# A change to a kernel

A Trainium2 kernel in raw Bass for eight cores. Each change is traced through the code before it is run; then its result is given, and at the end why.

## The inputs

From the reference program:

~~~python
D_MODEL = 1024
BATCH = 1
SEQ = 4096
DEPTH = 1
GRID_W = 64
CTX_LEN = 256
D_MIX = D_MODEL
D_A = D_MIX // 2
D_B = D_MIX - D_A
CHUNK = 128
SGU_GROUPS = 4
SGU_CH = D_A // SGU_GROUPS
NA_HEAD_DIM = 64
NA_HEADS = D_B // NA_HEAD_DIM
WIN_R = 8
WIN_C = 16
D_IN = 3 * D_A + 4 * D_B
BRANCH_WIDTHS = (D_A, D_A, D_A, D_B, D_B, D_B, D_B)
SPLIT_POINTS = tuple(int(s) for s in np.cumsum(BRANCH_WIDTHS)[:-1])
KV_START = 3 * D_A + D_B
KV_END = 3 * D_A + 3 * D_B
EPS = 1e-6
NEG_INF = -1e30
kernel_name = "hybrid_sgu_natten_prefix_block"
_drawn_inputs = setup_inputs
def setup_inputs(seed: int = 0) -> dict:
    key = jax.random.key(seed)
    ks = jax.random.split(key, 16)
    f32 = jnp.float32
    nrm = lambda k, shape: jax.random.normal(k, shape, dtype=f32)
    return {
        "x": nrm(ks[0], (BATCH, SEQ, D_MODEL)),
        "c": nrm(ks[1], (BATCH, D_MODEL)),
        "ctx": nrm(ks[2], (BATCH, CTX_LEN, D_MODEL)),
        "c_ctx": nrm(ks[3], (D_MODEL,)),
        "w_ada": nrm(ks[4], (DEPTH, D_MODEL, 3 * D_MODEL)) * (0.5 * D_MODEL ** -0.5),
        "b_ada": nrm(ks[5], (DEPTH, 3 * D_MODEL)) * 0.02,
        "norm_g": 1.0 + 0.02 * nrm(ks[6], (DEPTH, D_MODEL)),
        "w_in": nrm(ks[7], (DEPTH, D_MODEL, D_IN)) * D_MODEL ** -0.5,
        "sgu_norm_g": 1.0 + 0.02 * nrm(ks[8], (DEPTH, D_A)),
        "w_spatial": nrm(ks[9], (DEPTH, SGU_GROUPS, CHUNK, CHUNK)) * CHUNK ** -0.5,
        "b_spatial": nrm(ks[10], (DEPTH, SGU_GROUPS, CHUNK)) * 0.02,
        "q_norm_g": 1.0 + 0.02 * nrm(ks[11], (DEPTH, NA_HEAD_DIM)),
        "k_norm_g": 1.0 + 0.02 * nrm(ks[12], (DEPTH, NA_HEAD_DIM)),
        "rpb": nrm(ks[13], (DEPTH, NA_HEADS, 2 * WIN_R - 1, 2 * WIN_C - 1)) * 0.02,
        "w_out": nrm(ks[14], (DEPTH, D_MIX, D_MODEL)) * D_MIX ** -0.5,
    }
def setup_inputs(seed=0):
    import zlib
    import numpy as np
    out = dict(_drawn_inputs(seed))
    spreads = {}
    factors = {'ctx': 5.773,
     'b_ada': 6.379,
     'norm_g': 8.0,
     'sgu_norm_g': 8.0,
     'b_spatial': 8.0,
     'q_norm_g': 8.0,
     'k_norm_g': 8.0,
     'rpb': 8.0}
    for name, (base, spread) in spreads.items():
        noise = np.random.default_rng([zlib.crc32(name.encode()), seed]).standard_normal(out[name].shape)
        drawn = base * np.exp(spread * noise) if base else spread * noise
        out[name] = __import__('jax').numpy.asarray(drawn.astype(out[name].dtype))
    for name, factor in factors.items():
        out[name] = (out[name] * factor).astype(out[name].dtype)
    return out
~~~

## The kernel

This version passes the check below. Parts that the changes do not touch are left out, as marked.

~~~python
from contextlib import ExitStack
import numpy as np
import concourse.bass as bass
from concourse import mybir
F32 = mybir.dt.float32
F32R = mybir.dt.float32r
ACT = mybir.ActivationFunctionType
ALU = mybir.AluOpType
AX = mybir.AxisListType
CORES = 8
P = 128
D = 1024
KT = D // P
SEQ, CTX = 4096, 256
DA = 512
GROUPS = 4
H, DH = 8, 64
GW = 64
ROWS = SEQ // GW // CORES
OWN = ROWS * GW
OT = OWN // P
WR, WC = 8, 16
RPR, RPC = 2 * WR - 1, 2 * WC - 1
SLOTS = 2 * ROWS
LT = SLOTS * GW // P
TILES = LT + CTX // P
GR, HC = 4, 32
NG = OWN // P
KR, KC = GR + WR - 1, HC + WC // 2
LAT = KR * KC
KEYS = LAT + CTX
CR = 3
CHUNKS = [(r * KC, min(CR, KR - r) * KC) for r in range(0, KR, CR)] + [(LAT, P), (LAT + P, P)]
LC = len(CHUNKS) - 2
TR = KR + GR - 1
# ... lines 36 to 41 left out
FIRST = OT
LATE = FIRST - 1
# ... lines 44 to 48 left out
PRING = 4
SRING, AHEAD = 3, 3
V_STORES = 4
# ... lines 52 to 59 stand in the diff
COL_BANKS, TOK_BANKS = (0, 1, 2, 3), (4, 5, 6, 7)
B_SCORE = (2, 0)
B_PT, B_O = 4, (6, 7)
# ... lines 63 to 69 left out
def v_bank(t):
    return FIRST_V[t] if t < LATE else (6 if t % 2 else 0)
def key_turns(t, job):
    late = [(LATE, "v"), (FIRST, "k"), (FIRST, "v"), (FIRST + 1, "k"), (FIRST + 1, "v")]
# ... lines 74 to 76 left out
def build_program(nc):
# ... lines 78 to 83 left out
    wmod_d = inp("w_mod", [KT, P, 2 * D])
# ... lines 85 to 88 left out
    sgu_d = inp("sgu_norm_g", [1, DA])
    rpb_d = inp("rpb_rows", [NG // 2, H * TR * TW])
    mask_d = inp("mask", [NG, P, LAT])
    y_d = nc.dram_tensor("y", [OWN, D], F32, kind="ExternalOutput").ap()
    v_d = nc.dram_tensor("v_rows", [2, SLOTS, KC, DA], F32, kind="Internal").ap()
    table_d = nc.dram_tensor("bias_tables", [NG, HC, H * TR, KC], F32, kind="Internal").ap()
    es = ExitStack()
    def sb(name, shape, dt=F32, stack=es):
        return stack.enter_context(nc.sbuf_tensor(name, shape, dt))
    def overlay(name, *stages):
        made, most = [], 0
        for stage in stages:
            with ExitStack() as here:
                made.append([sb(n, s, dt, here) for n, s, dt in stage])
            most = max(most, sum(int(np.prod(s[1:])) for _, s, _ in stage))
        sb(name, [P, most])
        return made
    def sem(name):
# ... lines 107 to 117 stand in the diff
    v_sumsq, v_meansq, v_rstd = (sb(n, [P, OT, GROUPS]) for n in ("v_sumsq", "v_meansq", "v_rstd"))
    least, den, rden_col = sb("least", [P, SRING]), sb("den", [P, 2, H]), sb("rden_col", [P, H])
    bias, mask = [sb(f"bias{i}", [P, KEYS]) for i in range(BRING)], [sb(f"mask{i}", [P, LAT]) for i in range(2)]
    w_a = sb("w_a", [P, KT, 2, DA], F32R)
    raw = [sb(f"w_raw{i}", [P, DA]) for i in range(RAW)]
# ... lines 123 to 131 stand in the diff
        [(f"x_res{i}", [P, D], F32) for i in range(OT)] + [(f"result{i}", [P, DA], F32) for i in range(4)])
# ... lines 133 to 147 stand in the diff
        [("spread_pad", [P, OT * DA], F32), ("gate_cond", [P, D], F32), ("gate_tanh", [P, D], F32),
         ("branch_pad", [P, 2 * OWN], F32), ("w_gate0", [P, D], F32), ("w_gate1", [P, D], F32)],
        [("v_gate", [P, OT, DA], F32), ("mixed", [P, GROUPS, OWN], F32)]
        + [(f"branch{c}", [P, OWN], F32) for c in range(GROUPS)],
        [(f"v_win{i}", [P, DA], F32) for i in range(LC)]
        + [("p_T0", [P, len(CHUNKS), P], F32), ("p_T1", [P, len(CHUNKS), P], F32)]
# ... lines 154 to 160 stand in the diff
    p_T, v_win, rden = attending[LC:LC + 2], (attending[:LC], attending[LC + 2:LC + 2 + LC]), attending[-1]
    (junk,), (ws_T, bs_bc, sgu_bc), late_p_T = overlay(
        "at_spatial", [("junk", [P, D], F32)],
        [("ws_T", [P, GROUPS, P], F32), ("bs_bc", [P, GROUPS, P], F32), ("sgu_bc", [P, DA], F32)],
        [(f"p_T{i}", [P, len(CHUNKS), P], F32) for i in (2, 3)])
    p_T = (*late_p_T, *p_T)
    banks = es.enter_context(nc.psum_tensor("banks", [P, 8, DA], F32))
    bank_pairs = banks[:].rearrange("p b c -> p (b c)")
# ... lines 169 to 171 left out
    wmod_in = [sem(f"w_mod_in{i}") for i in range(3)]
# ... lines 173 to 176 left out
    vwin_in = [[sem(f"v_win_in{i}_{j}") for j in range(LC)] for i in range(2)]
    bias_in = [sem(f"bias_in{i}") for i in range(BRING)]
# ... lines 179 to 189 stand in the diff
    columns_in, rstd_spread = sem("x_columns_in"), sem("x_rstd_spread")
    x_turned, x_taken_act, x_taken_dve = sem("x_turned"), sem("x_taken_act"), sem("x_taken_dve")
# ... lines 192 to 206 left out
        sem(n) for n in ("gate_tanhed", "gate_cond_ready", "gate_used", "gate_summed",
                         "gate_spread", "gate_made"))
# ... lines 209 to 216 left out
    def w_slot(n):
        if n < NKV:
            return (w_b if n % 2 else w_a)[:, n // 2]
        return w_a[:, n % KT]
    def x_place(t):
        return {2: x_third, 3: x_fourth}.get(t, x_t[t % 2])
# ... lines 223 to 226 left out
    def taken(t, half):
        if t < 2:
            return x_taken_act, 2 * t + half + 1
        return (x_taken_dve, t - 1) if half else (x_taken_act, t + 3)
    def x_square_count(t):
        return t + 1 - (t >= 1) - (t >= 3)
    def normed_place(t):
        return (normed_first, normed_second, x_third, x_fourth)[t]
    def split_count(n):
# ... lines 236 to 241 stand in the diff
        ks = slice(4 * half, 4 * half + 4)
        return s_hi[t % 2][:, ks], s_lo[t % 2][:, ks]
    def three_products(bank, left, right, first, last):
        nc.tensor.matmul(bank, left[0], right[0], start=first, stop=False)
        nc.tensor.matmul(bank, left[0], right[1], start=False, stop=False)
        return nc.tensor.matmul(bank, left[1], right[0], start=False, stop=last)
    def sides(parity):
        return (slice(0, DH), slice(DH, P))[::1 - 2 * parity]
    def key_places(t, parity):
        rows, others = sides(parity)
        at = SLOT_OF[t] * GW if t < LT else SLOTS * GW + (t - LT) * P
        hi, lo = (k_T[side, parity:H:2, at:at + P] for side in (rows, others))
        return banks[rows, turn_bank(t)].rearrange("p (h c) -> p h c", h=H // 2), rows, hi, lo
    def query_piece(t, parity, row):
        rows, _ = sides(parity)
        groups, at = slice(t // 2 * 2, t // 2 * 2 + 2), slice(2 * (t % 2) + row, P, GR)
        src = banks[rows, TOK_BANKS[t]].rearrange("p (h r b c) -> p h r b c", h=H // 2, r=2, b=2)[:, :, row]
        return src, rows, *(q[rows, part, parity:H:2, groups, at] for part in range(2))
    def group_tokens(ap, g):
        rg, half = divmod(g, 2)
        rows = ap[:, :, rg * GR * GW:(rg + 1) * GR * GW].rearrange("p a (r c) -> p a r c", c=GW)
        return rows[:, :, :, half * HC:(half + 1) * HC]
    with es, nc.Block() as block:
        @block.sync
        def _(sp):
            def load_x(t):
                if t >= FIRST + 2:
                    sp.wait_ge(x_squared, x_square_count(t - 2))
                elif t >= FIRST:
                    sp.wait_ge(*x_norm_count(t - FIRST))
                sp.dma_start(x_place(t)[:], x_d[t]).then_inc(x_arrived(t)[0], 16)
            def load_columns(t):
                if t == FIRST:
                    sp.wait_ge(x_turned, 2)
                else:
                    sp.wait_ge(h_made, h_seq(t, 0))
# ... lines 278 to 286 stand in the diff
                sp.dma_start(raw[n % RAW][:], w_d[n]).then_inc(raw_in[n % RAW], 16)
            def store_v(t):
# ... lines 289 to 292 left out
                        sp.dma_start(v_d[half, SLOT_OF[t] + r], v_sb[t % 2][at:at + KC, :]).then_inc(v_out[t % 2], 16)
            sp.dma_start(cols[:], cols_d).then_inc(cols_in, 16)
# ... lines 295 to 308 stand in the diff
            load_x(FIRST + 2)
            load_columns(FIRST + 1)
            for t in range(LATE):
                store_v(t)
            for t in range(LATE, TILES):
# ... lines 314 to 317 left out
                if t < LT:
                    store_v(t)
                if t - LATE < NG:
                    g = t - LATE
# ... lines 322 to 326 left out
            sp.dma_start(bs_bc[:].rearrange("p g c -> p (g c)"), bs_d.to_broadcast([P, GROUPS * P])
                         ).then_inc(spatial_in, 16)
            sp.dma_start(sgu_bc[:], sgu_d.to_broadcast([P, DA])).then_inc(spatial_in, 16)
# ... lines 330 to 332 left out
            sp.dma_start(gate_cond[:], cond_d.to_broadcast([P, D])).then_inc(gate_cond_in, 16)
            for b in range(2):
                sp.wait_ge(v_out[b], V_STORES * 16 * LT // 2)
            def load_gate(k):
                if k >= 2:
                    sp.wait_ge(gate_used, k - 1)
                sp.dma_start(w_gate[k % 2][:], wgate_d[k]).then_inc(wgate_in[k % 2], 16)
            def copy_queries(parity, part):
                sp.wait_ge(turned_split, TILES + OT)
                rows, others = sides(parity)
# ... lines 343 to 345 left out
            def load_values(g, j):
# ... lines 347 to 354 left out
                rows = slice(GR * rg + CR * j, GR * rg + min(CR * (j + 1), KR))
                sp.dma_start(v_win[g % 2][j][0:CHUNKS[j][1], :], v_d[half, rows].rearrange("r c d -> (r c) d")
                             ).then_inc(vwin_in[g % 2][j], 16)
            def load_bias(t):
# ... lines 359 to 361 left out
                rows = bass.AP(table_d.tensor, (g * HC * H * TR + h * TR + GR - 1) * KC,
# ... lines 363 to 392 left out
            for t in range(BRING, ITEMS):
# ... lines 394 to 403 left out
                if 2 * H <= t < 2 * H + RAW:
                    load_w(NIN + KT + t - 2 * H)
# ... lines 406 to 408 left out
            for n in range(NIN + KT + RAW, NW):
                load_w(n)
            for r in range(2 * OT):
                i, half = divmod(r, 2)
                sp.wait_ge(result_ready, r + 1)
                sp.dma_start(y_d[i * P:(i + 1) * P, half * DA:(half + 1) * DA], result[r % 4][:]
# ... lines 415 to 418 left out
        def _(pool):
            nc.gpsimd.memset(ident[:], 0.0).then_inc(ident_cleared, 1)
            nc.gpsimd.memset(minus_half[:], -0.5).then_inc(half_ready, 1)
# ... lines 422 to 427 stand in the diff
            def root_x(t):
                pool.wait_ge(x_meaned, t + 1)
                nc.gpsimd.tensor_tensor(x_rstd[:, t:t + 1], x_meansq[:, t:t + 1], minus_half[:, 0:1],
                                        ALU.pow).then_inc(x_rooted, 1)
            def root_heads(i):
                pool.wait_ge(meaned, i + 1)
# ... lines 434 to 454 stand in the diff
                if t + 2 < TILES:
                    root_x(t + 2)
                root_heads(t)
            def split_w(n):
                pool.wait_ge(w_hi, n + 1)
                w = w_slot(n)
                nc.gpsimd.tensor_tensor(w[:, 1, :], raw[n % RAW][:], w[:, 0, :].bitcast(F32), ALU.subtract
                                        ).then_inc(w_split_pool, 1)
            for t in range(OT):
                root_heads(TILES + t)
            for n in POOL_SPLITS:
                split_w(n)
# ... lines 467 to 478 left out
            for c in range(GROUPS):
                pool.wait_ge(ga_silued, c + 1)
                pool.wait_ge(branch_used, GROUPS)
                nc.gpsimd.tensor_tensor(branch[c][:], branch[c][:], mixed[:, c, :], ALU.mult
# ... lines 483 to 485 left out
        @block.tensor
        def _(pe):
# ... lines 488 to 496 stand in the diff
                    last = nc.tensor.transpose(banks[:, B_X[t][half], k * P:(k + 1) * P],
                                               normed_place(t)[:, at:at + P], ident[:])
# ... lines 499 to 507 stand in the diff
            def tile_product(t, bank, weights, k):
                rows = slice(t * P, (t + 1) * P) if t < OT else slice(0, P)
                left = ((act_hi, act_lo) if t < OT else (s_hi[t % 2], s_lo[t % 2]))
                return three_products(banks[:, bank], [a[:, k, rows] for a in left],
                                      [weights[:, k, 0, :], weights[:, k, 1, :]], k == 0, k == KT - 1)
            def turn_heads(i, bank):
                pe.wait_ge(qk_normed, i + 1)
                for k in range(H // 2):
                    at = slice(k * P, (k + 1) * P)
                    last = nc.tensor.transpose(banks[:, bank, at], qkn[i % 2][:, at], ident[:])
                last.then_inc(turned, 1)
            def turn_keys(t):
                if t < 2:
                    pe.wait_ge(v_copied, t + 2)
                elif t == 2:
                    pe.wait_ge(qk_normed, FIRST)
                else:
# ... lines 525 to 542 stand in the diff
                for weights, first_banks, done in ((w_a, FIRST_K, k_done), (w_b, FIRST_V, v_done)):
                    for t, bank in enumerate(first_banks):
# ... lines 545 to 550 stand in the diff
                pe.wait_ge(qk_normed, t - 1 if t >= FIRST + 2 else FIRST_K.index(k_bank(t)) + 1)
                for k in range(KT):
                    last = tile_product(t, k_bank(t), w_a, k)
                last.then_inc(k_done, 1)
                if key_turns(t, "k") is not None:
                    turn_keys(key_turns(t, "k"))
            def values(t):
                if t == FIRST:
                    pe.wait_ge(qk_normed, FIRST_K.index(v_bank(t)) + 1)
                else:
                    pe.wait_ge(v_copied, 1 if t == LATE else t - 1)
# ... lines 562 to 564 left out
                if key_turns(t, "v") is not None:
                    turn_keys(key_turns(t, "v"))
            values(LATE)
# ... lines 568 to 591 left out
            def queries_free(t):
                if t == 0:
                    pe.wait_ge(h_made, h_seq(TILES - 1, 1) + 1)
                if t in (1, 3):
                    pe.wait_ge(qk_normed, LT + 1 + t // 2)
# ... lines 597 to 692 left out
            def out_products(i, half, second):
                rows = slice(i * P, (i + 1) * P)
# ... lines 695 to 745 left out
        def _(act):
            def round_w(n):
# ... lines 748 to 754 left out
                elif n >= NKV:
                    act.wait_ge(k_done, TILES)
                nc.scalar.activation(w_slot(n)[:, 0, :], raw[n % RAW][:], ACT.Copy).then_inc(w_hi, 1)
            def square_x(t):
                act.wait_ge(*x_arrived(t))
                if t >= 2:
                    act.wait_ge(x_squared, x_square_count(t) - 1)
                nc.scalar.activation(junk[:], x_place(t)[:], ACT.Square, accum_out=x_sumsq[:, t:t + 1]
                                     ).then_inc(x_squared, 1)
            def norm_x(t):
# ... lines 765 to 782 stand in the diff
                                     banks[:, B_X[t][half]].rearrange("p (k c) -> p k c", k=4), ACT.Copy
                                     ).then_inc(x_taken_act, 1)
            def make_first_h(j):
                act.wait_ge(cols_made, j + 1)
                if j == 0:
                    for half in range(2):
                        act.wait_ge(*taken(FIRST - 1, half))
                if j >= 2:
                    act.wait_ge(h_split, j - 1)
                nc.scalar.activation(hf[j % 2][:, 0:FIRST * P], xn_T[:, j, :], ACT.Identity, scale=a_col[:, 0, j:j + 1],
                                     bias=b_col[:, 0, j:j + 1]).then_inc(h_made, 1)
                act.wait_ge(h_made, j + 1)
                nc.scalar.activation(act_hi[:, j, 0:FIRST * P], hf[j % 2][:, 0:FIRST * P], ACT.Copy
                                     ).then_inc(h_rounded, 1)
            def round_h(t, half):
                s = h_seq(t, half)
# ... lines 799 to 806 stand in the diff
                                                bias=b_col[:, int(t >= LT), j:j + 1])
                last.then_inc(h_rounded, 1)
            def square_heads(i):
# ... lines 810 to 817 left out
                nc.scalar.activation(squares[:], banks[:, bank], ACT.Square).then_inc(squared, 1)
            def copy_v(t):
                act.wait_ge(v_done, t + 1)
                if 2 <= t < LT:
                    act.wait_ge(v_out[t % 2], V_STORES * 16 * (t // 2))
                nc.scalar.activation(v_sb[t % 2][:] if t < LT else v_ctx[:, t - LT, :], banks[:, v_bank(t)],
                                     ACT.Copy).then_inc(v_copied, 1)
            def round_keys(t):
                act.wait_ge(turned, t + 1)
                for parity in range(2):
                    src, rows, hi, _ = key_places(t, parity)
                    nc.scalar.activation(hi, src, ACT.Identity, scale=cols[rows, C_GK:C_GK + 1]).then_inc(turned_hi, 1)
            def round_queries(t):
                act.wait_ge(turned, TILES + t + 1)
                for parity in range(2):
                    for row in range(2):
                        src, rows, hi, _ = query_piece(t, parity, row)
                        last = nc.scalar.activation(hi, src, ACT.Identity, scale=gq[rows])
# ... lines 836 to 842 stand in the diff
            take_x(0, 0)
            norm_x(3)
# ... lines 845 to 866 stand in the diff
            copy_v(0)
            for half in range(2):
                round_h(FIRST, half)
# ... lines 870 to 877 stand in the diff
            for half in range(2):
                round_h(FIRST + 1, half)
            for t in range(FIRST, TILES):
# ... lines 881 to 883 left out
                if t + 2 < TILES:
                    square_x(t + 2)
                square_heads(t)
                if key_turns(t, "k") is not None:
# ... lines 888 to 892 left out
                if key_turns(t, "v") is not None:
# ... lines 894 to 898 left out
            nc.scalar.activation(gate_tanh[:], gate_cond[:], ACT.Tanh, scale=0.5).then_inc(gate_tanhed, 1)
# ... lines 900 to 910 left out
            for c in range(GROUPS):
                act.wait_ge(gb_done, c + 1)
                nc.scalar.activation(sg_T[:, c, :], banks[:, COL_BANKS[c]], ACT.Tanh, scale=0.5).then_inc(gb_tanhed, 1)
# ... lines 914 to 918 left out
            for t in range(OT):
                act.wait_ge(va_done, t + 1)
                nc.scalar.activation(v_gate[:, t, :], banks[:, TOK_BANKS[t]], ACT.Gelu).then_inc(va_gelued, 1)
# ... lines 922 to 926 left out
                for g in range(GROUPS):
                    at = slice(g * P, (g + 1) * P)
                    last = nc.scalar.activation(squares[:, at], v_gate[:, t, at], ACT.Square,
                                                accum_out=v_sumsq[:, t, g:g + 1])
# ... lines 931 to 936 left out
            for c in range(GROUPS):
                act.wait_ge(ua_done, c + 1)
                act.wait_ge(mix_biased, OT)
                nc.scalar.activation(branch[c][:], banks[:, COL_BANKS[c]], ACT.Gelu).then_inc(ua_gelued, 1)
# ... lines 941 to 952 left out
            def copy_probs(t):
# ... lines 954 to 958 left out
                rows = CHUNKS[0][1]
# ... lines 960 to 967 left out
            def round_outa(c):
                act.wait_ge(outa_made, c + 1)
                act.wait_ge(ga_done, GROUPS)
                nc.scalar.activation(act_hi[:, c, :], branch[c][:], ACT.Copy).then_inc(outa_rounded, 1)
# ... lines 972 to 999 left out
        def _(dve):
            def split_w(n):
                dve.wait_ge(w_hi, n + 1)
                w = w_slot(n)
                nc.vector.tensor_tensor(w[:, 1, :], raw[n % RAW][:], w[:, 0, :].bitcast(F32), ALU.subtract
                                        ).then_inc(w_split, 1)
            def mean_x(t):
                if t in (1, 3):
                    dve.wait_ge(x_squared_dve, 1 + t // 2)
                else:
                    dve.wait_ge(x_squared, x_square_count(t))
                nc.vector.tensor_scalar(x_meansq[:, t:t + 1], x_sumsq[:, t:t + 1], 1.0 / D, EPS,
                                        ALU.mult, ALU.add).then_inc(x_meaned, 1)
            def take_x(t):
                dve.wait_ge(x_turned, 2 * t + 2)
                nc.vector.tensor_copy(xn_T[:, 4:KT, t * P:(t + 1) * P],
                                      banks[:, B_X[t][1]].rearrange("p (k c) -> p k c", k=4)).then_inc(x_taken_dve, 1)
# ... lines 1017 to 1037 left out
            def sum_heads(i):
# ... lines 1039 to 1046 left out
                nc.vector.tensor_scalar(h_meansq[:, i % 2], h_sumsq[:, i % 2], 1.0 / DH, EPS, ALU.mult, ALU.add).then_inc(meaned, 1)
            def norm_heads(i):
# ... lines 1049 to 1052 left out
                nc.vector.tensor_tensor(
                    qkn[i % 2][:].rearrange("p (h d) -> p h d", h=H), banks[:, bank].rearrange("p (h d) -> p h d", h=H),
                    h_rstd[:, i % 2].unsqueeze(2).to_broadcast([P, H, DH]), ALU.mult).then_inc(qk_normed, 1)
            def split_keys(t):
                for parity in range(2):
                    src, rows, hi, lo = key_places(t, parity)
                    dve.wait_ge(turned_hi, 2 * t + parity + 1)
                    last = nc.vector.scalar_tensor_tensor(
                        out=lo, in0=src, scalar=cols[rows, C_GK:C_GK + 1], in1=hi.bitcast(F32),
                        op0=ALU.mult, op1=ALU.subtract)
                last.then_inc(turned_split, 1)
            def split_queries(t):
                for parity in range(2):
                    dve.wait_ge(turned_hi, 2 * (TILES + t) + parity + 1)
                    for row in range(2):
                        src, rows, hi, lo = query_piece(t, parity, row)
                        for b in range(2):
                            last = nc.vector.scalar_tensor_tensor(
# ... lines 1071 to 1102 stand in the diff
                                    ).then_inc(consts_ready, 1)
# ... lines 1104 to 1141 stand in the diff
            for half in range(2):
                modulate(FIRST, half)
            sum_heads(1)
# ... lines 1145 to 1149 left out
            for half in range(2):
                modulate(FIRST + 1, half)
            split_keys(0)
# ... lines 1153 to 1160 stand in the diff
                if t + 1 < TILES:
                    for half in range(2):
                        split_h(t + 1, half)
                if t + 2 < TILES:
                    mean_x(t + 2)
                sum_heads(t)
                if key_turns(t, "k") is not None:
# ... lines 1168 to 1180 stand in the diff
                        split_w(NKV + k)
                if key_turns(t, "v") is not None:
                    split_keys(key_turns(t, "v"))
            split_keys(TILES - 1)
            for k in range(4, KT):
                split_w(NKV + k)
            dve.wait_ge(gate_tanhed, 1)
            nc.vector.scalar_tensor_tensor(out=gate_cond[:], in0=gate_tanh[:], scalar=1.0, in1=gate_cond[:],
                                           op0=ALU.add, op1=ALU.mult).then_inc(gate_cond_ready, 1)
            dve.wait_ge(gate_cond_ready, 1)
            def sum_gate(k):
                dve.wait_ge(wgate_in[k % 2], 16 * (k // 2 + 1))
                nc.vector.tensor_tensor_reduce(
                    out=w_gate[k % 2][:], in0=w_gate[k % 2][:], in1=gate_cond[:], scale=0.5, scalar=0.0,
                    op0=ALU.mult, op1=ALU.add, accum_out=gate_col[:, k:k + 1]).then_inc(gate_used, 1)
            for k in range(HALF):
                split_w(NKV + KT + k)
# ... lines 1198 to 1252 left out
            for t in range(OT):
                dve.wait_ge(mix_done, t + 1)
                nc.vector.tensor_tensor(mixed[:, :, t * P:(t + 1) * P],
                                        banks[:, TOK_BANKS[t]].rearrange("p (g c) -> p g c", g=GROUPS), bs_bc[:],
                                        ALU.add).then_inc(mix_biased, 1)
# ... lines 1258 to 1260 left out
            for c in range(GROUPS):
                dve.wait_ge(ua_gelued, c + 1)
                nc.vector.scalar_tensor_tensor(out=mixed[:, c, :], in0=branch[c][:], scalar=0.5,
                                               in1=mixed[:, c, :], op0=ALU.mult, op1=ALU.mult).then_inc(branch_used, 1)
            split_w(n + HALF)
            dve.wait_ge(gate_spread, 1)
            nc.vector.tensor_copy(gate_bc[:], bank_pairs[:, 0:D]).then_inc(gate_made, 1)
# ... lines 1268 to 1322 left out
            def scale_gate(g):
                dve.wait_ge(recip_turned, g + 1)
                gate = group_tokens(sg_T[:], g)
                nc.vector.tensor_tensor(gate, by_group(B_O[1 - g % 2]), gate, ALU.mult).then_inc(gate_scaled, 1)
            def gate_outputs(g):
# ... lines 1328 to 1330 left out
                nc.vector.tensor_tensor(out, by_group(B_O[g % 2]), out, ALU.mult).then_inc(outb_made, 1)
# ... lines 1332 to 1371 left out
def window_masks(core):
    rows = SEQ // GW
# ... lines 1374 to 1390 left out
    return masks.reshape(NG, P, LAT)
def kernel(x, c, ctx, c_ctx, w_ada, b_ada, norm_g, w_in, sgu_norm_g, w_spatial, b_spatial, q_norm_g, k_norm_g, rpb,
# ... lines 1393 to 1396 left out
    x2, ctx2 = f(x)[0].reshape(SEQ // GW, GW, D), f(ctx)[0].reshape(CTX // P, P, D)
    column = lambda v: f(v).reshape(-1, P).T
    cond = f(c).reshape(1, D)
    b = f(b_ada)[0]
    both = lambda v: np.tile(f(v)[0], 2)[:, None]
    cols = np.concatenate([column(f(norm_g)[0]), column(b[:D]), column(b[D:2 * D]), column(b[2 * D:]),
# ... lines 1403 to 1409 stand in the diff
    weights = np.concatenate([np.stack([k_b, v_b], axis=1).reshape(2 * KT, P, DA), q_b, g_b, v_a, u_a, g_a, out])
    shared = {
        "cols": cols, "cond": cond, "w_mod": w_mod, "w_gate": w_gate, "weights": weights,
        "w_spatial_t": f(w_spatial)[0].transpose(2, 0, 1).reshape(P, GROUPS * P),
        "b_spatial": f(b_spatial)[0].reshape(1, GROUPS * P), "sgu_norm_g": f(sgu_norm_g),
# ... lines 1415 to 1418 left out
    for core in range(CORES):
        slots = [SLOT_OF[t] + r for t in range(LT) for r in range(2)]
        tiles = x2[[grid_row(core, s) for s in slots]].reshape(LT, P, D)
        rows = np.concatenate([tiles, ctx2])
        table_rows = [list(range(TR)) for _ in range(NG // 2)]
        if core == 0:
            table_rows[0][:GR] = range(RPR - GR, RPR)
        in_maps.append({
            **shared, "x_rows": rows, "x_columns": rows[FIRST:].reshape(-1, P, KT, P).transpose(0, 3, 2, 1), "mask": window_masks(core),
            "rpb_rows": np.stack([padded[:, picked] for picked in table_rows]).reshape(NG // 2, H * TR * TW)})
# ... lines 1429 to 1433 left out
~~~

## The check

Each version is built for the chip and then run in the instruction-level simulator with its race detector on. The run must end, and the outputs must be finite and agree with the reference within bounds. A version can fail by a data race, a semaphore race, a deadlock, NaN or inf, wrong values, a read of memory that it has not written, or a refusal by the build. The simulator fills memory that was never written with NaN and refuses most reads of bytes that still belong to an earlier tile.

## Change 1, to the kernel above

~~~diff
--- before.py
+++ after.py
@@ -52,8 +52,8 @@
 NKV, NIN, NW = 2 * KT, 7 * KT, 9 * KT
 C_NORM, C_SHIFT, C_SCALE, C_GATE, C_COND, C_GQ, C_GK, NCOL = (*(i * KT for i in range(5)), 6 * KT, 6 * KT + 1, 6 * KT + 2)
 SLOT_OF = [GR + 2 * i for i in range(OT)] + [0, 2, GR + ROWS, GR + ROWS + 2]
-B_COND = (2, 6)
-B_X = ((4, 1), (0, 5), (2, 3), (4, 1))
+B_MOD, QUADS = 4, 4
+B_X = ((7, 1), (0, 5), (2, 3), (6, 1))
 B_RSTD = 4
 B_TURN = (1, 2, 3)
 FIRST_K, FIRST_V = (7, 5, 0, 1), (6, 2, 3)
@@ -107,11 +107,11 @@
         return es.enter_context(nc.semaphore(name))
     ident = sb("ident", [P, P])
     cols = sb("cols_sb", [P, NCOL])
-    mods, gate_col = sb("mods", [P, 2, 2, KT]), sb("gate_col", [P, KT])
+    gate_col = sb("gate_col", [P, KT])
     scale1 = sb("scale1", [P, KT])
-    cond_tanh, cond_col = sb("cond_tanh", [P, 2 * KT]), sb("cond_col", [P, 2 * KT])
+    cond_tanh, pick = sb("cond_tanh", [P, 2 * KT]), sb("pick", [P, 2])
     gq = sb("gq_scaled", [P, 1])
-    a_col, b_col, scaled = (sb(n, [P, 2, KT]) for n in ("a_col", "b_col", "scaled"))
+    a_col, b_col = (sb(n, [P, 2, KT]) for n in ("a_col", "b_col"))
     minus_half = sb("minus_half", [P, 16])
     x_sumsq, x_meansq, x_rstd = (sb(n, [P, TILES]) for n in ("x_sumsq", "x_meansq", "x_rstd"))
     h_sumsq, h_meansq, h_rstd = (sb(n, [P, 2, H]) for n in ("h_sumsq", "h_meansq", "h_rstd"))
@@ -123,9 +123,9 @@
     act_hi, act_lo = sb("act_hi", [P, KT, OWN], F32R), sb("act_lo", [P, KT, OWN], F32R)
     v_ctx = sb("v_ctx", [P, CTX // P, DA])
     gate_bc = sb("gate_bc", [P, D])
-    weighted = gate_bc
+    square_out = gate_bc
     (*w_mod, xn_T), (k_T,) = overlay(
-        "at_keys", [(f"w_mod{i}", [P, 2, D], F32) for i in range(3)] + [("xn_T", [P, KT, FIRST * P], F32)],
+        "at_keys", [(f"w_mod{i}", [P, KT, 2 * P], F32) for i in range(3)] + [("xn_T", [P, KT, FIRST * P], F32)],
         [("k_T", [P, H, SLOTS * GW + CTX], F32R)])
     (w_b,), (q,), out_bufs = overlay(
         "at_queries", [("w_b", [P, KT, 2, DA], F32R)], [("q", [P, 2, H, NG, P], F32R)],
@@ -133,15 +133,15 @@
     x_res, result = out_bufs[:OT], out_bufs[OT:]
     x_t, (sg_T,) = overlay("at_silu", [(f"x_t{i}", [P, D], F32) for i in range(2)],
                            [("silu_gT", [P, GROUPS, OWN], F32)])
-    (cond_latent, cond_context), (qkn0, qkn1, _, squares), at_scores = overlay(
-        "at_scores", [("cond_latent", [P, D], F32), ("cond_context", [P, D], F32)],
+    (cond_st, *mod_part), (qkn0, qkn1, _, squares), at_scores = overlay(
+        "at_scores", [("cond_st", [P, KT, P // QUADS], F32)] + [(f"mod_part{i}", [P, 2 * P], F32) for i in range(2)],
         [("qkn0", [P, DA], F32), ("qkn1", [P, DA], F32), ("context_pad", [P, D], F32), ("squares", [P, DA], F32)],
         [(f"scores{i}", [P, KEYS], F32) for i in range(SRING)])
-    cond, qkn, scores = (cond_latent, cond_context), (qkn0, qkn1), at_scores
-    (normed_first, _, x_third, weighted0, normed_second, weighted1, x_fourth), streaming, spreading, gating, attending = overlay(
+    qkn, scores = (qkn0, qkn1), at_scores
+    (normed_first, _, x_third, _, normed_second, _, x_fourth), streaming, spreading, gating, attending = overlay(
         "at_stream",
         [("normed_first", [P, D], F32), ("start_pad", [P, D], F32)]
-        + [(n, [P, D], F32) for n in ("x_third", "weighted_context0", "normed_second", "weighted_context1", "x_fourth")],
+        + [(n, [P, D], F32) for n in ("x_third", "second_pad", "normed_second", "third_pad", "x_fourth")],
         [("x_cols", [P, KT, P], F32), ("hf0", [P, GROUPS * P], F32), ("hf1", [P, GROUPS * P], F32)]
         + [(n, [P, KT, P], F32R) for n in ("s_hi0", "s_hi1", "s_lo0", "s_lo1")]
         + [("v_sb0", [P, DA], F32), ("v_sb1", [P, DA], F32)],
@@ -154,7 +154,6 @@
         + [(f"v_win{LC + i}", [P, DA], F32) for i in range(LC)]
         + [("stream_pad", [P, DA], F32), ("rden", [P, DA], F32)])
     x_cols, hf0, hf1, s_hi0, s_hi1, s_lo0, s_lo1, v_sb0, v_sb1 = streaming
-    weighted_context = (weighted0, weighted1)
     hf, s_hi, s_lo, v_sb = (hf0, hf1), (s_hi0, s_hi1), (s_lo0, s_lo1), (v_sb0, v_sb1)
     gate_cond, gate_tanh, w_gate = spreading[1], spreading[2], spreading[4:6]
     v_gate, mixed, branch = gating[0], gating[1], gating[2:]
@@ -179,11 +178,10 @@
     mask_in = [sem(f"mask_in{i}") for i in range(2)]
     xres_in, y_out = sem("x_res_in"), [sem(f"y_out{i}") for i in range(4)]
     ident_cleared, ident_ready, half_ready = sem("ident_cleared"), sem("ident_ready"), sem("half_ready")
-    consts_ready, cond_tanhed, cond_made, cond_spread = (
-        sem("consts_ready"), sem("cond_tanhed"), sem("cond_made"), sem("cond_spread"))
-    cond_ready, context_cond_ready = sem("cond_ready"), sem("context_cond_ready")
-    mods_ready, cols_made = sem("mods_ready"), sem("cols_made")
-    context_weighted, context_mods, context_cols = sem("context_weighted"), sem("context_mods"), sem("context_cols")
+    consts_ready, cond_tanhed, cond_cleared, cond_made, picked, pick_made = (
+        sem(n) for n in ("consts_ready", "cond_tanhed", "cond_cleared", "cond_made", "picked", "pick_made"))
+    mods_summed, mods_taken, mods_turned, cols_made = (
+        sem(n) for n in ("mods_summed", "mods_taken", "mods_turned", "cols_made"))
     w_hi, w_split, w_split_pool, w_used = sem("w_hi"), sem("w_split"), sem("w_split_pool"), sem("w_used")
     x_squared, x_meaned, x_rooted, x_normed = sem("x_squared"), sem("x_meaned"), sem("x_rooted"), sem("x_normed")
     x_squared_dve, x1_normed = sem("x_squared_dve"), sem("x1_normed")
@@ -236,6 +234,7 @@
         if n in POOL_SPLITS:
             return w_split_pool, n - POOL_SPLITS.start + 1
         return w_split, n + 1 - (len(POOL_SPLITS) if n >= POOL_SPLITS.stop else 0)
+    mod_places = banks[:, B_MOD, 2 * P:2 * P + 2], banks[:, B_MOD, 2 * P + 2:2 * P + 4]
     def h_seq(t, half):
         return KT + 2 * (t - FIRST) + half
     def h_parts(t, half):
@@ -278,9 +277,8 @@
                 sp.dma_start(x_cols[:], x_cols_d[t - FIRST]).then_inc(columns_in, 16)
             def load_mod(j):
                 if j >= 3:
-                    sp.wait_ge(mods_ready, 2 * (j - 2))
-                    sp.wait_ge(context_weighted, 2 * (j - 2))
-                sp.dma_start(w_mod[j % 3][:].rearrange("p s d -> p (s d)"), wmod_d[j]).then_inc(wmod_in[j % 3], 16)
+                    sp.wait_ge(mods_summed, j - 2)
+                sp.dma_start(w_mod[j % 3][:].rearrange("p k c -> p (k c)"), wmod_d[j]).then_inc(wmod_in[j % 3], 16)
             def load_w(n):
                 if n >= RAW:
                     sp.wait_ge(*split_count(n - RAW))
@@ -295,14 +293,12 @@
             for t in range(FIRST):
                 load_x(t)
             load_mod(0)
-            load_w(0)
-            load_w(1)
             load_mod(1)
-            for j in range(1, KT):
+            for j in range(KT):
                 load_w(2 * j)
                 load_w(2 * j + 1)
-                if j + 1 < KT:
-                    load_mod(j + 1)
+                if j + 2 < KT:
+                    load_mod(j + 2)
             load_x(FIRST)
             load_columns(FIRST)
             load_x(FIRST + 1)
@@ -422,6 +418,7 @@
             pool.wait_ge(ident_cleared, 1)
             nc.gpsimd.affine_select(out=ident[:], in_=ident[:], compare_op=ALU.not_equal, fill=1.0, base=0,
                                     pattern=[[-1, P]], channel_multiplier=1).then_inc(ident_ready, 1)
+            nc.gpsimd.memset(cond_st[:], 0.0).then_inc(cond_cleared, 1)
             pool.wait_ge(half_ready, 1)
             for b in range(BRING):
                 nc.gpsimd.memset(bias[b][:, LAT:KEYS], 0.0).then_inc(bias_cleared, 1)
@@ -434,21 +431,10 @@
                 if i >= 2:
                     pool.wait_ge(qk_normed, i - 1)
                 nc.gpsimd.tensor_tensor(h_rstd[:, i % 2], h_meansq[:, i % 2], minus_half[:, 0:H], ALU.pow).then_inc(rooted, 1)
-            def weigh_context(j):
-                if j == 0:
-                    pool.wait_ge(context_cond_ready, 1)
-                pool.wait_ge(wmod_in[j % 3], 16 * (j // 3 + 1))
-                for s in range(2):
-                    if j:
-                        pool.wait_ge(context_mods, 2 * j + s - 1)
-                    nc.gpsimd.tensor_tensor(weighted_context[s][:], w_mod[j % 3][:, s, :], cond[1][:], ALU.mult
-                                            ).then_inc(context_weighted, 1)
             for t in range(FIRST):
                 root_x(t)
-            for j in range(KT):
-                weigh_context(j)
-                if j >= KT - 2:
-                    root_x(FIRST + j + 2 - KT)
+            for t in range(FIRST, FIRST + 2):
+                root_x(t)
             for i in range(FIRST):
                 root_heads(i)
             for t in range(FIRST, TILES):
@@ -488,9 +474,7 @@
             def turn_x(t, half):
                 if half == 0:
                     pe.wait_ge(*x_norm_count(t))
-                if t == 2:
-                    pe.wait_ge(cond_ready, 1)
-                elif t == LATE:
+                if t == LATE:
                     pe.wait_ge(*taken(0, half))
                 for k in range(4):
                     at = (4 * half + k) * P
@@ -499,9 +483,7 @@
                 last.then_inc(x_turned, 1)
             def spread_rstd(t):
                 pe.wait_ge(x_rooted, t + 1)
-                if t == FIRST:
-                    pe.wait_ge(*taken(LATE, 0))
-                else:
+                if t > FIRST:
                     pe.wait_ge(h_made, h_seq(t, 0))
                 nc.tensor.transpose(banks[:, B_RSTD, 0:P], x_rstd[:, t:t + 1].to_broadcast([P, P]), ident[:]
                                     ).then_inc(rstd_spread, 1)
@@ -525,18 +507,31 @@
                     pe.wait_ge(turned_split, t - 2)
                 turn_heads(t, turn_bank(t))
             pe.wait_ge(ident_ready, 1)
-            pe.wait_ge(cond_made, 1)
-            for i in range(2):
-                for k in range(KT):
-                    at, column = B_COND[i] * DA + k * P, i * KT + k
-                    last = nc.tensor.transpose(bank_pairs[:, at:at + P],
-                                               cond_col[:, column:column + 1].to_broadcast([P, P]), ident[:])
-                last.then_inc(cond_spread, 1)
             for t in range(FIRST):
                 for half in range(2):
                     turn_x(t, half)
-            pe.wait_ge(cond_ready, 1)
-            pe.wait_ge(context_cond_ready, 1)
+            def sum_mods(j):
+                if j == 0:
+                    pe.wait_ge(cond_made, 1)
+                else:
+                    pe.wait_ge(cols_made, j)
+                pe.wait_ge(wmod_in[j % 3], 16 * (j // 3 + 1))
+                for k in range(KT):
+                    rows = slice(k % QUADS * (P // QUADS), (k % QUADS + 1) * (P // QUADS))
+                    last = nc.tensor.matmul(banks[rows, B_MOD, 0:2 * P], cond_st[:, k, :], w_mod[j % 3][:, k, :],
+                                            start=(k < QUADS), stop=(k >= KT - QUADS))
+                last.then_inc(mods_summed, 1)
+            def turn_mods(j):
+                if j == 0:
+                    pe.wait_ge(pick_made, 1)
+                pe.wait_ge(mods_taken, j + 1)
+                for s in range(2):
+                    last = nc.tensor.matmul(mod_places[s], mod_part[j % 2][:, s * P:(s + 1) * P], pick[:],
+                                            start=True, stop=True)
+                last.then_inc(mods_turned, 1)
+            for j in range(2):
+                sum_mods(j)
+                turn_mods(j)
             for j in range(KT):
                 pe.wait_ge(w_split, 2 * j + 2)
                 pe.wait_ge(h_split, j + 1)
@@ -545,6 +540,8 @@
                         last = tile_product(t, bank, weights, j)
                         if j == KT - 1:
                             last.then_inc(done, 1)
+                    if j + 2 < KT:
+                        (sum_mods if weights is w_a else turn_mods)(j + 2)
                     if j == KT - 1 and weights is w_a:
                         spread_rstd(FIRST)
             def keys(t):
@@ -765,18 +762,15 @@
                 act.wait_ge(x_rooted, t + 1)
                 nc.scalar.activation(normed_place(t)[:], x_place(t)[:], ACT.Copy, scale=x_rstd[:, t:t + 1]
                                      ).then_inc(x_normed, 1)
-            def sum_context(j, s):
-                act.wait_ge(context_weighted, 2 * j + s + 1)
-                nc.scalar.activation(weighted_context[s][:], weighted_context[s][:], ACT.Copy, scale=0.5,
-                                     accum_out=mods[:, 1, s, j:j + 1]).then_inc(context_mods, 1)
+            def take_mods(j):
+                act.wait_ge(mods_summed, j + 1)
+                if j >= 2:
+                    act.wait_ge(mods_turned, j - 1)
+                nc.scalar.activation(mod_part[j % 2][:], banks[:, B_MOD, 0:2 * P], ACT.Copy).then_inc(mods_taken, 1)
             def tanh_cond():
                 act.wait_ge(cols_in, 16)
                 nc.scalar.activation(cond_tanh[:], cols[:, C_COND:C_COND + 2 * KT], ACT.Tanh, scale=0.5
                                      ).then_inc(cond_tanhed, 1)
-            def take_cond():
-                act.wait_ge(cond_spread, 1)
-                nc.scalar.activation(cond_latent[:], bank_pairs[:, B_COND[0] * DA:B_COND[0] * DA + D], ACT.Copy
-                                     ).then_inc(cond_ready, 1)
             def take_x(t, half):
                 act.wait_ge(x_turned, 2 * t + half + 1)
                 nc.scalar.activation(xn_T[:, 4 * half:4 * half + 4, t * P:(t + 1) * P],
@@ -799,8 +793,6 @@
                 act.wait_ge(h_made, s + 1)
                 if t >= FIRST + 2:
                     act.wait_ge(v_done, t - 1)
-                elif t == FIRST + 1:
-                    act.wait_ge(context_mods, 2 * KT)
                 for k in range(4):
                     j, at = 4 * half + k, slice(k * P, (k + 1) * P)
                     last = nc.scalar.activation(h_parts(t, half)[0][:, k], hf[s % 2][:, at], ACT.Identity,
@@ -836,7 +828,6 @@
                     last.then_inc(turned_hi, 1)
             tanh_cond()
             square_x(0)
-            take_cond()
             norm_x(0)
             square_x(2)
             norm_x(2)
@@ -845,22 +836,20 @@
             take_x(0, 1)
             take_x(1, 0)
             take_x(1, 1)
+            take_x(2, 0)
+            take_x(3, 0)
+            take_mods(0)
+            make_first_h(0)
+            take_mods(1)
             round_w(0)
             round_w(1)
-            take_x(2, 0)
-            take_x(3, 0)
-            make_first_h(0)
             for j in range(1, KT):
+                make_first_h(j)
                 round_w(2 * j)
                 round_w(2 * j + 1)
-                sum_context(j - 1, 0)
-                if j == 1:
-                    sum_context(0, 1)
-                make_first_h(j)
-                if j == KT - 1:
-                    square_x(FIRST)
-                if j > 1:
-                    sum_context(j - 1, 1)
+                if j + 1 < KT:
+                    take_mods(j + 1)
+            square_x(FIRST)
             square_x(FIRST + 1)
             square_heads(0)
             square_heads(1)
@@ -870,8 +859,6 @@
             copy_v(1)
             square_heads(2)
             copy_v(2)
-            for s in range(2):
-                sum_context(KT - 1, s)
             copy_v(LATE)
             round_keys(0)
             square_heads(LATE)
@@ -1071,32 +1058,30 @@
                                 out=lo[:, :, b], in0=src[:, :, b], scalar=gq[rows], in1=hi[:, :, b].bitcast(F32),
                                 op0=ALU.mult, op1=ALU.subtract)
                 last.then_inc(turned_split, 1)
-            def sum_latent(j, s):
-                dve.wait_ge(wmod_in[j % 3], 16 * (j // 3 + 1))
-                if j or s:
-                    dve.wait_ge(mods_ready, 2 * j + s)
-                else:
-                    dve.wait_ge(x_squared_dve, 2)
-                nc.vector.tensor_tensor_reduce(
-                    out=weighted[:], in0=w_mod[j % 3][:, s, :], in1=cond[0][:], scale=0.5, scalar=0.0,
-                    op0=ALU.mult, op1=ALU.add, accum_out=mods[:, 0, s, j:j + 1]).then_inc(mods_ready, 1)
             def make_cols(j):
-                dve.wait_ge(mods_ready, 2 * j + 2)
-                nc.vector.tensor_scalar(b_col[:, 0, j:j + 1], mods[:, 0, 0, j:j + 1],
-                                        cols[:, C_SHIFT + j:C_SHIFT + j + 1], None, ALU.add)
-                nc.vector.tensor_scalar(a_col[:, 0, j:j + 1], mods[:, 0, 1, j:j + 1], scale1[:, j:j + 1],
+                dve.wait_ge(mods_turned, j + 1)
+                shift, scale = mod_places
+                nc.vector.tensor_scalar(b_col[:, :, j], shift, cols[:, C_SHIFT + j:C_SHIFT + j + 1], None, ALU.add)
+                nc.vector.tensor_scalar(a_col[:, :, j], scale, scale1[:, j:j + 1],
                                         cols[:, C_NORM + j:C_NORM + j + 1], ALU.add, ALU.mult).then_inc(cols_made, 1)
             def square_x(t):
                 dve.wait_ge(*x_arrived(t))
                 if t > 1:
                     dve.wait_ge(x_squared_dve, 1)
                 nc.vector.tensor_tensor_reduce(
-                    out=weighted[:], in0=x_place(t)[:], in1=x_place(t)[:], scale=1.0, scalar=0.0, op0=ALU.mult,
+                    out=square_out[:], in0=x_place(t)[:], in1=x_place(t)[:], scale=1.0, scalar=0.0, op0=ALU.mult,
                     op1=ALU.add, accum_out=x_sumsq[:, t:t + 1]).then_inc(x_squared_dve, 1)
             dve.wait_ge(cond_tanhed, 1)
-            nc.vector.scalar_tensor_tensor(out=cond_col[:], in0=cond_tanh[:], scalar=1.0,
-                                           in1=cols[:, C_COND:C_COND + 2 * KT], op0=ALU.add, op1=ALU.mult
-                                           ).then_inc(cond_made, 1)
+            dve.wait_ge(cond_cleared, 1)
+            halves = lambda ap: ap.rearrange("p (c k) -> p c k", c=2)
+            nc.vector.scalar_tensor_tensor(out=cond_st[:, :, 0:2].rearrange("p k c -> p c k"), in0=halves(cond_tanh[:]),
+                                           scalar=1.0, in1=halves(cols[:, C_COND:C_COND + 2 * KT]), op0=ALU.add,
+                                           op1=ALU.mult).then_inc(cond_made, 1)
+            dve.wait_ge(ident_ready, 1)
+            nc.vector.tensor_reduce(pick[:], ident[:].rearrange("p (q c) -> p c q", q=QUADS)[:, 0:2, :], AX.X, ALU.add
+                                    ).then_inc(picked, 1)
+            dve.wait_ge(picked, 1)
+            nc.vector.tensor_scalar(pick[:], pick[:], 0.5, None, ALU.mult).then_inc(pick_made, 1)
             dve.wait_ge(cols_in, 16)
             nc.vector.tensor_scalar(scale1[:], cols[:, C_SCALE:C_SCALE + KT], 1.0, None, ALU.add)
             nc.vector.tensor_scalar(gq[:], cols[:, C_GQ:C_GQ + 1], -DH ** -0.5, None, ALU.mult
@@ -1104,38 +1089,27 @@
             mean_x(0)
             square_x(1)
             mean_x(1)
-            dve.wait_ge(cond_spread, 2)
-            nc.vector.tensor_copy(cond_context[:], bank_pairs[:, B_COND[1] * DA:B_COND[1] * DA + D]
-                                  ).then_inc(context_cond_ready, 1)
             dve.wait_ge(x_rooted, 2)
             nc.vector.tensor_scalar(normed_place(1)[:], x_place(1)[:], x_rstd[:, 1:2], None, ALU.mult
                                     ).then_inc(x1_normed, 1)
             mean_x(2)
             square_x(3)
             mean_x(3)
-            dve.wait_ge(cond_ready, 1)
-            dve.wait_ge(consts_ready, 1)
-            for s in range(2):
-                sum_latent(0, s)
-            make_cols(0)
             take_x(2)
             take_x(3)
-            split_w(0)
-            split_w(1)
+            dve.wait_ge(consts_ready, 1)
+            make_cols(0)
             for j in range(KT):
-                if j and j + 1 < KT:
-                    sum_latent(j + 1, 0)
                 dve.wait_ge(h_rounded, j + 1)
                 own = slice(0, FIRST * P)
                 nc.vector.tensor_tensor(act_lo[:, j, own], hf[j % 2][:, own], act_hi[:, j, own].bitcast(F32),
                                         ALU.subtract).then_inc(h_split, 1)
-                if j + 1 < KT:
-                    if j == 0:
-                        sum_latent(1, 0)
-                    sum_latent(j + 1, 1)
+                if j == 0:
+                    make_cols(1)
+                split_w(2 * j)
+                split_w(2 * j + 1)
+                if 0 < j < KT - 1:
                     make_cols(j + 1)
-                    split_w(2 * j + 2)
-                    split_w(2 * j + 3)
             mean_x(FIRST)
             mean_x(FIRST + 1)
             sum_heads(0)
@@ -1153,8 +1127,6 @@
             norm_heads(2)
             sum_heads(LATE)
             for t in range(FIRST, TILES):
-                if t + 1 == LT:
-                    dve.wait_ge(context_cols, 2)
                 if FIRST < t < TILES - 1:
                     for half in range(2):
                         modulate(t + 1, half)
@@ -1168,13 +1140,6 @@
                     split_keys(key_turns(t, "k"))
                 if t == FIRST:
                     norm_heads(LATE)
-                if t == FIRST + 1:
-                    dve.wait_ge(context_mods, 2 * KT)
-                    nc.vector.tensor_tensor(b_col[:, 1], mods[:, 1, 0], cols[:, C_SHIFT:C_SHIFT + KT], ALU.add)
-                    nc.vector.tensor_tensor(scaled[:, 1], mods[:, 1, 1], scale1[:], ALU.add).then_inc(context_cols, 1)
-                    dve.wait_ge(context_cols, 1)
-                    nc.vector.tensor_tensor(a_col[:, 1], scaled[:, 1], cols[:, C_NORM:C_NORM + KT], ALU.mult
-                                            ).then_inc(context_cols, 1)
                 norm_heads(t)
                 if t == TILES - 1:
                     for k in range(4):
@@ -1403,7 +1368,8 @@
                            column(cond), column(c_ctx),
                            both(q_norm_g), both(k_norm_g)], axis=1)
     channels = f(w_ada)[0].T.reshape(3, KT, P, D)
-    w_mod, w_gate = channels[0:2].transpose(1, 2, 0, 3).reshape(KT, P, 2 * D), channels[2]
+    w_mod = f(w_ada)[0][:, :2 * D].reshape(KT, P, 2, KT, P).transpose(3, 1, 0, 2, 4).reshape(KT, P, 2 * D)
+    w_gate = channels[2]
     blocks = f(w_in)[0].reshape(KT, P, 7, DA).transpose(2, 0, 1, 3)
     u_a, v_a, g_a, q_b, k_b, v_b, g_b = blocks
     out = f(w_out)[0].reshape(2, KT // 2, P, 2, DA).transpose(0, 3, 1, 2, 4).reshape(2 * KT, P, DA)
~~~

### Trace

1. The diff, hunk by hunk.
 - Constants: `B_COND` goes. `B_MOD = 4`, `QUADS = 4`, and `B_X` becomes (7,1),(0,5),(2,3),(6,1).
 - Buffers: `mods`, `cond_col`, `scaled` go and `pick` is new. `w_mod` is viewed as [P, 8, 256]. `cond_st` and `mod_part0/1` lie in "at_scores". The context scratch in "at_stream" becomes pads.
 - Semaphores: seven leave and six arrive (`cond_cleared`, `picked`, `pick_made`, `mods_summed`, `mods_taken`, `mods_turned`).
 - SP: `load_mod(j)` waits `mods_summed`, and two mods are preloaded.
 - Pool: clears `cond_st`. `weigh_context` is gone.
 - PE: waits leave `turn_x` and `spread_rstd`. `sum_mods` and `turn_mods` arrive.
 - ACT: `take_mods` arrives and `sum_context` and `take_cond` go.
 - DVE: `make_cols` reads PSUM for both conditions, `pick` is built, and the `context_cols` block is removed.
 - Host: a new `w_mod` order.

2. Host layout and arithmetic. `reshape(KT, P, 2, KT, P)` names k, p, s, j, c. `transpose(3, 1, 0, 2, 4)` gives j, p, k, s, c, so a row holds k*256 + s*128 + c, the [P, KT, 2P] view. s=0 is shift and s=1 is scale, as before. `cond_st[p,k,c]` is `(tanh+1)*cond` for conditions 0 and 1; columns 2..31 are Pool's zeros. After `sum_mods`, partition 32q+c holds condition c summed over k=q and k=q+4. `pick` sums `ident[p, 32q+c]` over q, so it is 1 where p%32 = c, then times 0.5. The product [128, 2] is 0.5 times the whole sum, silu's factor. The values agree with the old formula.

3. Does accumulation survive four groups in one bank? k=0..3 have `start=True` on partitions 0-31, 32-63, 64-95 and 96-127; k=4..7 add. The Trainium skill's PSUM page says that a first matmul clears only the bank's quadrants that it writes. M is exactly 32, so no group clears another's bits. In `turn_mods`, start on columns 256:258 and then on 258:260 clears bits but not data, and neither accumulates afterwards. All 128 partitions of columns 0:256 are written before ACT reads them.

4. Operand legality. Stationary [128, 32] and moving [128, 256] are both fp32, output 1 KiB in one bank at start partitions 0/32/64/96, which the skill's TensorE page allows as column tiles. All use the same 128 rows, so no different row tiles meet in the bank. The second pair is [128,128] by [128,2], also fp32. `tensor_scalar` takes one PSUM tensor and SBUF pointer scalars. The `pick` reduction is SBUF fp32, [P,2,4] to [P,2]. The Pool memset is in SBUF.

5. Bank 4 between engines. `sum_mods(0)` is the first user, since `B_X` no longer names 4. ACT waits `mods_summed` j+1, and PE waits `mods_taken` j+1 before `turn_mods(j)`. DVE waits `mods_turned` j+1, and PE waits `cols_made` j before `sum_mods(j)`. For j=2, `cols_made` 2 means that `make_cols(1)` has finished; `mods_taken` 2 came even earlier. At j=7 `cols_made` 7 does the same. ACT's next read needs `mods_summed`, itself behind the DVE reads. No two engines meet in the bank.

6. Does `spread_rstd(FIRST)` collide with the last bank-4 read, now that it waits only `x_rooted` 5? It is issued in PE trip 7, after `h_split` 8. That follows `h_rounded` 8, from `make_first_h(7)`, which waited `cols_made` 8. `make_cols(7)` is therefore finished. The removed wait protected an x bank that is no longer bank 4.

7. The other banks. x2 uses 2,3, which nothing spreads into now, so losing `cond_ready` is sound. x3 half 1 reuses bank 1 and waits `taken(0, 1)`; banks 6 and 7 have a single x use. The products into 7,5,0,1,6,2,3 wait `h_split` 1. It follows `make_first_h(0)`, which waits `taken(3, 0)` = ACT count 6 and `taken(3, 1)` = DVE count 2, the last of each.

8. Start of the new chain. PE: `sum_mods(0)`, `turn_mods(0)`, then `sum_mods(1)` waits `cols_made` 1. ACT: `take_mods(0)`, `make_first_h(0)`, `take_mods(1)`. DVE: both `take_x`, `make_cols(0)`, then `h_rounded` 1, `h_split` 1, `make_cols(1)`, splits 0 and 1. `make_cols(1)` needs `turn_mods(1)`, which needs `take_mods(1)`, behind no later DVE work. PE trip 0 then meets `h_split` 1 and `w_split` 2.

9. Middle trip, j=3. ACT: `make_first_h(3)` needs `cols_made` 4. `make_cols(3)` stands in DVE trip 2 and needs `mods_turned` 4, from PE trip 1, which needs `take_mods(3)` in ACT trip 2. ACT's `take_mods(4)` needs `sum_mods(4)`, PE trip 2, with `w_split` 6 and `h_split` 3, both from DVE trip 2 before its `make_cols(3)`. `sum_mods(4)` then waits `cols_made` 4. No cycle. Last: `sum_mods`/`turn_mods` 7 in PE trip 5, `take_mods(7)` in ACT trip 6, `make_cols(7)` in DVE trip 6. Each stage runs eight times.

10. Loads. `load_mod(3)` waits `mods_summed` 1, the reader of slot 0; `load_mod(7)` waits 5, the reader `sum_mods(4)` of slot 1. `wmod_in` counts 16, 32, 48 are each awaited before the next load. At SP j=5, `load_mod(7)` needs `sum_mods(4)` in PE trip 2, which needs weights through 5, issued earlier. The value of `RAW` is left out; the old count rule on splits still advances without SP's later loads.

11. End of the loop. `spread_rstd(FIRST)` needs `root_x(4)`, which needs `mean_x(4)` after DVE trip 7 and `square_x(4)` after ACT trip 7. Neither trip waits for PE's trip 7, so moving `square_x(FIRST)` closes no cycle. Pool may block in `root_x(4)`, but no Pool weight split precedes it in the old order either.

12. Overlays. `cond_st` fills elements 0-255, `mod_part0` 256-511 and `mod_part1` 512-767 of "at_scores", under `qkn0` and `qkn1`. `norm_heads` comes after `k_done`, which PE raises after its last `turn_mods`, and matmuls complete in order. `mod_part` reuse waits `mods_turned` j-1. `k_T` follows `turned`, later than all `w_mod` and `xn_T` reads. `s_hi1` and `s_lo1` now cover plain pads, so dropping the `context_mods` wait leaves no reader.

13. Are context columns visible to later users? Both indices of `a_col` and `b_col` are written by `make_cols`. ACT waited `cols_made` 8 in `make_first_h(7)`, and DVE waited `h_rounded` 8 in trip 7, which follows it. The `modulate` body is left out, but any read there is behind that wait. `b_col` is written just before the incrementing `a_col` instruction, in the strict FIFO.

14. First writes and same-engine reads. DVE writes `cond_st` after `cond_cleared`, and PE waits `cond_made`. `pick` waits `ident_ready`, `picked`, then PE `pick_made`. `scale1` waits `consts_ready`. `square_out` overwrites are ordered by `x_squared_dve`.

15. No fault follows from the printed lines. The riskiest new access is PE rewriting bank 4 beside DVE's column reads; `pe.wait_ge(cols_made, j)` closes it, and the `h_split` 8 chain closes the rstd transpose. A pass is forecast, with some risk left in unseen lines and in the builder's view of 32-column fp32 tiles.

Verdict before the run: it passes the check (chance of passing: 84 in 100).

### Result

The version passed the check. It also gave the right result on a Trainium2 chip.

## Why change 1 passed

A near version failed with a data race:

~~~text
PsumBankConflict: PSUM bank conflict (core 0): DVE READ(banks) and the earlier PE WRITE(banks) both use PSUM bank 4, partitions 0-31, and nothing orders them: the earlier instruction is PE instruction #47 and engine DVE is only synchronized with PE instructions through #42.
Prior Instruction I-694 :  PE Matmult out=[dt.float32@banks_set+2048:[[4096, 32], [1, 256]]] in=[dt.float32@w_mod1_set+1024:[[2048, 128], [1, 256]], dt.float32@cond_st_set+128:[[256, 128], [1, 32]]] start_tensor_calc=False stop_tensor_calc=True tile_size=(128, 32) tile_position=(0, 0) 
[cut]
~~~

From that version to this one:

~~~diff
--- before.py
+++ after.py
@@ -235,7 +235,5 @@
             return w_split_pool, n - POOL_SPLITS.start + 1
         return w_split, n + 1 - (len(POOL_SPLITS) if n >= POOL_SPLITS.stop else 0)
-    def mod_places(j):
-        at = 2 * P + 4 * (j % 2)
-        return banks[:, B_MOD, at:at + 2], banks[:, B_MOD, at + 2:at + 4]
+    mod_places = banks[:, B_MOD, 2 * P:2 * P + 2], banks[:, B_MOD, 2 * P + 2:2 * P + 4]
     def h_seq(t, half):
         return KT + 2 * (t - FIRST) + half
@@ -517,5 +515,5 @@
                     pe.wait_ge(cond_made, 1)
                 else:
-                    pe.wait_ge(mods_taken, j)
+                    pe.wait_ge(cols_made, j)
                 pe.wait_ge(wmod_in[j % 3], 16 * (j // 3 + 1))
                 for k in range(KT):
@@ -527,9 +525,7 @@
                 if j == 0:
                     pe.wait_ge(pick_made, 1)
-                elif j >= 2:
-                    pe.wait_ge(cols_made, j - 1)
                 pe.wait_ge(mods_taken, j + 1)
                 for s in range(2):
-                    last = nc.tensor.matmul(mod_places(j)[s], mod_part[j % 2][:, s * P:(s + 1) * P], pick[:],
+                    last = nc.tensor.matmul(mod_places[s], mod_part[j % 2][:, s * P:(s + 1) * P], pick[:],
                                             start=True, stop=True)
                 last.then_inc(mods_turned, 1)
@@ -1065,5 +1061,5 @@
             def make_cols(j):
                 dve.wait_ge(mods_turned, j + 1)
-                shift, scale = mod_places(j)
+                shift, scale = mod_places
                 nc.vector.tensor_scalar(b_col[:, :, j], shift, cols[:, C_SHIFT + j:C_SHIFT + j + 1], None, ALU.add)
                 nc.vector.tensor_scalar(a_col[:, :, j], scale, scale1[:, j:j + 1],
~~~

The riskiest spot is PSUM bank 4. PE sums into columns 0:256, ACT copies them, PE writes the four turned columns at 256:260, and DVE reads those in `make_cols`. Different columns do not help: the Trainium skill's PSUM page makes a collision a matter of bank and 32-partition quadrant, and the message applies the same rule.

`sum_mods(j)` waits `pe.wait_ge(cols_made, j)`, so DVE's reads of step j-1 end before PE rewrites the bank. `mods_summed`, `mods_taken` and `mods_turned` order the other hand-overs.

The near version waited `mods_taken, j` there and alternated the column places by `j % 2`, with `cols_made` awaited by PE only in `turn_mods` from j = 2. Its message shows a matmul from `w_mod1` at element 1024 and `cond_st` at 128, which is k = 4, partitions 0-31. PE issues 32 x transposes, 8 matmuls in `sum_mods(0)` and 2 in `turn_mods(0)`, 42 in all. Instruction #47 is then k = 4 of `sum_mods(1)`. DVE is synchronized through #42, the end of `turn_mods(0)`, so its read is likely `make_cols(0)`; the message does not name that instruction. Separate columns kept the bytes apart but not the bank.

The trace in hindsight. The forecast was right. Step 5 decided it, by following bank 4 through ACT's copy, DVE's reads and `cols_made` to the next `sum_mods`; step 6 did the same for the rstd transpose. Step 10 left `RAW` open, and step 13 rested on an unseen `modulate` body, though the waits it named hold for any read there. The result settles the doubt in step 15: the build accepts the fp32 matmuls with 32-column tiles, and the chip run also gave right values.

To carry over. When a change puts several engines' small results into one PSUM bank, check that each engine's next access waits for every other engine's last read or write of that bank in the same quadrants, even where the columns are disjoint.
